# A change to a kernel

A Trainium2 kernel in Tile for eight cores. Each change is traced through the code before it is run; then its result is given, and at the end why.

## The inputs

From the reference program:

~~~python
D_MODEL = 1024
BATCH = 1
SEQ = 256
DEPTH = 2
HEAD_DIM = D_MODEL // 8
DILATED_CONFIGS = ((128, 1), (512, 4), (2048, 16))
N_GROUPS = len(DILATED_CONFIGS)
N_SLOT_HEADS = 4
N_ATTN_HEADS = N_GROUPS * N_SLOT_HEADS
QKV_WIDTH = 3 * N_ATTN_HEADS * HEAD_DIM
ATTN_WIDTH = N_SLOT_HEADS * HEAD_DIM
N_MEM = 256
N_MEM_HEADS = 4
MEM_WIDTH = N_MEM_HEADS * HEAD_DIM
N_FOURIER_GROUPS = 4
FOURIER_GROUP_DIM = HEAD_DIM
FOURIER_WIDTH = N_FOURIER_GROUPS * FOURIER_GROUP_DIM
MIX_WIDTH = ATTN_WIDTH + MEM_WIDTH
D_FF = ((8 * D_MODEL // 3 + 255) // 256) * 256
N_EXPERTS = 8
TOP_K = 2
D_FF_EXPERT = 7 * D_MODEL // 2
ALPHA = (2.0 * DEPTH) ** 0.25
BETA = (8.0 * DEPTH) ** -0.25
LN_EPS = 1e-5
NEG_INF = -1e30
N_EVEN = (DEPTH + 1) // 2
N_ODD = DEPTH // 2
kernel_name = "hybrid_dilated_fourier_memory_moe_encoder"
~~~

The reference program's inputs, by name, type and shape, before any split over the cores:

~~~text
x: bfloat16 [1, 256, 1024]
mem: bfloat16 [1, 256, 1024]
a_w_in: bfloat16 [1, 1024, 5120]
a_w_mem_kv: bfloat16 [1, 1024, 1024]
a_w_out: bfloat16 [1, 1024, 1024]
a_ln1_g: bfloat16 [1, 1024]
a_ln1_b: bfloat16 [1, 1024]
a_ffn_gate: bfloat16 [1, 1024, 2816]
a_ffn_up: bfloat16 [1, 1024, 2816]
a_ffn_down: bfloat16 [1, 2816, 1024]
a_ln2_g: bfloat16 [1, 1024]
a_ln2_b: bfloat16 [1, 1024]
b_w_in: bfloat16 [1, 1024, 1024]
b_fourier_g: bfloat16 [1, 4, 128]
b_w_mem_kv: bfloat16 [1, 1024, 1024]
b_w_out: bfloat16 [1, 1024, 1024]
b_ln1_g: bfloat16 [1, 1024]
b_ln1_b: bfloat16 [1, 1024]
b_router_w: bfloat16 [1, 1024, 8]
b_router_b: bfloat16 [1, 8]
b_moe_gate: bfloat16 [1, 8, 1024, 3584]
b_moe_up: bfloat16 [1, 8, 1024, 3584]
b_moe_down: bfloat16 [1, 8, 3584, 1024]
b_ln2_g: bfloat16 [1, 1024]
b_ln2_b: bfloat16 [1, 1024]
~~~

## The kernel

This version passes the check below. Parts that the changes do not touch are left out, as marked.

~~~python
import numpy as np
import concourse.bass as bass
from concourse import mybir
F32 = mybir.dt.float32
BF = mybir.dt.bfloat16
I32 = mybir.dt.int32
ALU = mybir.AluOpType
AF = mybir.ActivationFunctionType
AX = mybir.AxisListType
GROUPS = [list(range(8))]
ALL = ("core_a", "core_b", "hbm")
ALPHA = float(4.0 ** 0.25)
EPS = 1e-5
BIG = 1e34
def input_shard_spec():
    return {
        "a_ffn_gate": (None, None, ALL),
        "a_ffn_up": (None, None, ALL),
        "a_ffn_down": (None, ALL, None),
        "b_w_in": (None, None, ALL),
        "b_w_mem_kv": (None, None, ALL),
        "b_w_out": (None, ALL, None),
        "b_moe_gate": (None, ("core_a", "core_b"), None, "hbm"),
        "b_moe_up": (None, ("core_a", "core_b"), None, "hbm"),
        "b_moe_down": (None, ("core_a", "core_b"), "hbm", None),
    }
def _bf16(a):
    import ml_dtypes
    return np.ascontiguousarray(a).astype(ml_dtypes.bfloat16)
def _constants():
    p = np.arange(128)
    ident = np.eye(128, dtype=np.float32)
    ang = 2 * np.pi * np.outer(p, p) / 128
    cd = np.cos(ang) / np.sqrt(128.0)
    sd = np.sin(ang) / np.sqrt(128.0)
    common = np.concatenate([ident, cd, sd], axis=1)
    dil = ((64, 1), (64, 4), (64, 16))
    q = np.arange(256)
    core_b = np.zeros((8, 128, 512), np.float32)
    core_f = np.zeros((8, 128, 26), np.float32)
    slopes = np.exp2(-(np.arange(1, 13, dtype=np.float32) * np.float32(8.0 / 12)))
    for c in range(8):
        if c < 6:
            g, a = c // 2, c % 2
            side, d = dil[g]
            diff = q[None, :] - q[:, None]
            ok = (diff % d == 0) & (np.abs(diff) <= side * d)
            dm = np.where(ok, np.abs(diff), BIG)
            for h in range(2):
                sl = -slopes[g * 4 + 2 * a + h]
                hi = np.float32(_bf16(np.array([sl]))[0])
                core_f[c, :, h] = hi
                core_f[c, :, 20 + h] = sl - hi
            rel = [a, 2 + a, 4 + a]
        else:
            dm = np.zeros((256, 256))
            rel = [c]
        core_b[c, :, 0:512] = dm.reshape(2, 128, 256).transpose(1, 0, 2).reshape(128, 512)
        core_f[c, :, 2:10] = -1e30
        for r in rel:
            core_f[c, :, 2 + r] = 0.0
        core_f[c, 0:8, 10:18] = np.eye(8)
        core_f[c, c // 2 * 2, 18] = 1.0
        core_f[c, c // 2 * 2 + 1, 19] = 1.0
        core_f[c, :, 22] = p
        core_f[c, :, 23] = p + 128
        core_f[c, :, 24 + c // 4] = 1.0 if c >= 4 else np.sqrt(128.0) / 16.0
    odd = 2 * np.pi * np.outer(p, 2 * p + 1) / 256
    dft = np.concatenate([np.cos(odd), np.sin(odd)], axis=1) / np.sqrt(128.0)
    dist = np.concatenate([_bf16(core_b), core_f.view(_bf16(ident).dtype)], axis=2)
    return _bf16(common), np.ascontiguousarray(dist), _bf16(dft)
def kernel(tc, ins, outs):
    nc = tc.nc
    common_np, dist_np, dft_np = _constants()
    cst_common = nc.inline_tensor(common_np, name="cst_common")
    cst_dist = nc.inline_tensor(dist_np, name="cst_dist")
    cst_dft = nc.inline_tensor(dft_np, name="cst_dft")
    V, A, P, S, G = nc.vector, nc.scalar, nc.tensor, nc.sync, nc.gpsimd
    from contextlib import ExitStack
    with ExitStack() as es:
        ET = mybir.EngineType
        es.enter_context(tc.manual_schedule(engines={ET.SP, ET.Activation, ET.PE, ET.DVE}))
        keep = es.enter_context(tc.sbuf_pool(name="keep", bufs=1))
        psp = es.enter_context(tc.psum_pool(name="psp", bufs=4))
        def pbig(dt=F32):
            return psp.tile([128, 512 if dt == F32 else 1024], dt, tag="big", name="pbig")
        def ph(dt=F32):
            return psp.tile([128, 512 if dt == F32 else 1024], dt, tag="h", name="ph", bufs=3)
        warm_bank = [psp.tile([128, 512], F32, tag="w", name="warm", bufs=1)]
        zb = keep.tile([128, 512], BF, name="zb")
        V.memset(zb[:], 0.0)
        def warm(n):
            for _ in range(n):
                P.matmul(warm_bank[0][:], lhsT=zb[:, 0:128], rhs=zb[:], start=True, stop=True)
        cmn = keep.tile([128, 384], BF, name="cmn")
        cb = keep.tile([128, 564], BF, name="cb")
        cft = keep.tile([128, 256], BF, name="cft")
        cf = cb[:, 512:564].bitcast(F32)
        ident = cmn[:, 0:128]
        cd = cmn[:, 128:256]
        sd = cmn[:, 256:384]
        tri = keep.tile([128, 128], BF, name="tri")[:]
        iota_f = keep.tile([128, 256], BF, name="iota_f")[:]
        alphaI = keep.tile([128, 128], F32, name="alphaI")[:]
        BLK, XO = 24576, 6 * 24576 + 16384
        arena = es.enter_context(tc.sbuf_pool(name="arena", bufs=1))
        cur = {}
        def at(region, shape, dt, name):
            n = int(np.prod(shape[1:])) * (2 if dt == BF else 4)
            o = cur.get(region, region)
            cur[region] = o + (n + 31) // 32 * 32
            return arena.tile(shape, dt, name=name, offset=o)
        wg = [arena.tile([128, 8, 512], BF, name=f"wg{j}", offset=j * BLK) for j in range(4)]
        wu = [arena.tile([128, 8, 512], BF, name=f"wu{j}", offset=j * BLK + 8192) for j in range(4)]
        wd = [arena.tile([128, 4, 1024], BF, name=f"wd{j}", offset=j * BLK + 16384) for j in range(4)]
        R4, R5, R6, RX = 4 * BLK, 5 * BLK, 6 * BLK, XO + 8192
        xr = at(R4, [128, 2, 1024], BF, "xr")
        mr = at(R4, [128, 2, 1024], BF, "mr")
        wq = at(R4, [128, 8, 256], BF, "wq")
        wk = at(R4, [128, 8, 256], BF, "wk")
        wv = at(R4, [128, 8, 256], BF, "wv")
        wo = at(R5, [128, 2, 1024], BF, "wo")
        w2kv = at(R5, [128, 8, 128], BF, "w2kv")
        gr = at(R6, [18, 512], BF, "gr")
        fg = at(R6, [128, 8, 352], BF, "fg")
        fu = at(R6, [128, 8, 352], BF, "fu")
        fd = at(RX, [128, 3, 1024], BF, "fd")
        xin = ins["x"][0].rearrange("(t p) d -> p t d", p=128)
        S.dma_start(out=xr[:, 0, :], in_=xin[:, 0, :])
        S.dma_start(out=cmn[:, 0:128], in_=cst_common[:, 0:128])
        S.dma_start(out=xr[:, 1, :], in_=xin[:, 1, :])
        S.dma_start(out=mr[:], in_=ins["mem"][0].rearrange("(t p) d -> p t d", p=128))
        V.memset(gr[:], 0.0)
        G.iota(iota_f, pattern=[[1, 256]], base=0, channel_multiplier=0, allow_small_or_imprecise_dtypes=True)
        pid = nc.partition_id()
        ismem = nc.snap((pid + 2) // 8, min_val=0, max_val=1)
        par = nc.snap(pid % 2, min_val=0, max_val=1)
        grp = nc.snap(pid % 4, min_val=0, max_val=3)
        gb = keep.tile([128, 72], F32, name="gb")
        mean = keep.tile([128, 128], BF, name="mean")[:]
        xres = keep.tile([128, 8, 32], F32, name="xres")
        kvs = keep.tile([128, 256], BF, name="kvs")
        gsc = keep.tile([128, 2], F32, name="gsc")
        v2 = keep.tile([128, 2, 128], BF, name="v2")
        w2in = at(XO, [128, 8, 128], BF, "w2in")
        w2out = at(XO, [128, 1024], BF, "w2out")
        kvx = at(XO, [128, 8, 256], BF, "kvx")
        rw = keep.tile([128, 2, 32], BF, name="rw")
        rwf = keep.tile([128, 8, 8], F32, name="rwf")
        src = [keep.tile([128, 8, 4, 32], BF, name=f"src{k}") for k in range(2)]
        recv = [keep.tile([128, 8, 128], BF, name=f"recv{k}") for k in range(2)]
        evs = [keep.tile([128, 4, 256], BF, name=f"every{k}") for k in range(2)]
        every = [evs[b // 4][:, b % 4, :] for b in range(8)]
        lgx = keep.tile([8, 8, 32], F32, name="lgx")
        lgs = keep.tile([8, 32], F32, name="lgs")
        lgc = keep.tile([8, 1], F32, name="lgc")
        pay = [keep.tile([128, 4, 32], BF, name=f"pay{k}") for k in range(2)]
        zt = [keep.tile([128, 4, 32], F32, name=f"zt{k}") for k in range(2)]
        sq = [keep.tile([128, 4, 32], F32, name=f"sq{k}") for k in range(2)]
        zq = [[keep.tile([128, 4, 32], BF, name=f"zq{k}{q}") for q in range(2)] for k in range(2)]
        ms = keep.tile([128, 64], F32, name="ms")
        dgl = keep.tile([128, 8, 128], BF, name="dgl")
        tm = keep.tile([128, 64], F32, name="tm")
        onesb = keep.tile([128, 128], BF, name="onesb")
        epsc = keep.tile([128, 1], F32, name="epsc")
        SYNC = mybir.DependencyInfo(mybir.DependencyClass.Sync, mybir.DependencyReason.DATA)
        queue = []
        def pump(us, after):
            while queue and us > 0.3:
                if us < 0.6 and len(queue[0]) == 3:
                    queue[0:1] = queue[0][2]
                us -= queue[0][0]
                for d in queue.pop(0)[1]():
                    if after is not None:
                        tc.add_manual_dep(d.ins, after.ins.name, SYNC, reason="pace")
        def rsqrt(o, i):
            A.activation(out=o, in_=i, func=AF.Ln, bias=epsc[:, 0:1], scale=1.0)
            return A.activation(out=o, in_=o, func=AF.Exp, scale=-0.5)
        def table(silu):
            A.preload_act_table_set("silu_and_others" if silu else "natural_log_exp_and_others")
        table(False)
        def copy(eng, o, i):
            return A.activation(out=o, in_=i, func=AF.Copy) if eng is A else V.tensor_copy(o, i)
        def a2a():
            with tc.collective(replica_groups=GROUPS, shared_outs=[t[:] for t in recv], sems=2) as cc:
                incs = [cc.remote_dma_broadcast_einops(
                    recv[k][:], src[k][:].rearrange("p s b t -> p s (b t)"), remote_sem=cc.sems[k],
                    rearrange="R p S f -> S p R f") for k in range(2)]
                for k in range(2):
                    cc.wait_inc(cc.sems[k], incs[k], acquire=[recv[k][:]])
        def ag(dst, s, pat="R p f -> S p R f"):
            with tc.collective(replica_groups=GROUPS, shared_outs=[dst], sems=1) as cc:
                (sem,) = cc.sems
                inc = cc.remote_dma_broadcast_einops(dst, s, remote_sem=sem, repeat=pat)
                cc.wait_inc(sem, inc, acquire=[dst])
        def agx(*ahead):
            pairs = [(d[:], s_[:], "R p f -> S p R f") for d, s_ in ahead]
            pairs += [(evs[k][:].rearrange("p b (r t) -> p b r t", r=8), pay[k][:], "R p b t -> S p b R t")
                      for k in range(2)]
            outs_ = [d[:] for d, s_ in ahead] + [t[:] for t in evs]
            with tc.collective(replica_groups=GROUPS, shared_outs=outs_, sems=len(pairs)) as cc:
                incs = [cc.remote_dma_broadcast_einops(d, s_, remote_sem=cc.sems[i], repeat=pat)
                        for i, (d, s_, pat) in enumerate(pairs)]
                for i, inc in enumerate(incs):
                    cc.wait_inc(cc.sems[i], inc, acquire=[outs_[i]])
        rows = lambda w: w.rearrange("(h p c) f -> p h c f", p=128, c=4)
        cols = lambda ap, b: ap.rearrange("p (h f c) -> p h c f", f=128, c=4)[:, b // 4, b % 4, :]
        xflat = xres[:].rearrange("p b t -> p (b t)")
        def residual():
            ps = [pbig(), pbig()]
            for k in range(2):
                P.matmul(ps[k][:, 0:128], lhsT=alphaI, rhs=xflat[:, k * 128:(k + 1) * 128], start=True, stop=False,
                         skip_group_check=True)
            return ps
        def layernorm(ps, gi, bi, n=(0, 0, 0), router=False, last=False):
            z = [p[:, 0:128].rearrange("p (b t) -> p b t", b=4) for p in ps]
            pm = ph()
            flat = lambda ap: ap.rearrange("p b t -> p (b t)")
            for k in range(2):
                for r in range(8):
                    P.matmul(ps[k][:, 0:128], lhsT=ident, rhs=recv[k][:, r, :], start=False, stop=r == 7,
                             skip_group_check=True)
                A.activation(out=flat(zq[k][1][:]), in_=ps[k][:, 0:128], func=AF.Square)
                i = A.activation(out=flat(zq[k][0][:]), in_=ps[k][:, 0:128], func=AF.Copy)
            pump(n[0], i)
            for k in range(2):
                for q in (1, 0):
                    for b in range(4):
                        P.matmul(pm[:, q * 32:(q + 1) * 32], lhsT=mean, rhs=zq[k][q][:, b, :],
                                 start=k == 0 and q == 1 and b == 0, stop=k == 1 and b == 3, skip_group_check=True)
            i = V.tensor_copy(ms[:, 0:32], pm[:, 0:32])
            pump(n[1], i)
            bc = lambda ap: ap.unsqueeze(1).to_broadcast([128, 4, 32])
            bg = lambda k, i: gb[:, i * 8 + 4 * k:i * 8 + 4 * k + 4].unsqueeze(2).to_broadcast([128, 4, 32])
            V.tensor_tensor(out=tm[:, 0:32], in0=ms[:, 0:32], in1=ms[:, 0:32], op=ALU.mult)
            V.tensor_tensor(out=zt[0][:], in0=z[0], in1=bc(ms[:, 0:32]), op=ALU.subtract)
            i = V.tensor_tensor(out=tm[:, 32:64], in0=pm[:, 32:64], in1=tm[:, 0:32], op=ALU.subtract)
            pump(n[2], i)
            warm(4 if router else 7 if last else 0)
            rsqrt(tm[:, 0:32], tm[:, 32:64])
            V.tensor_tensor(out=zt[1][:], in0=z[1], in1=bc(ms[:, 0:32]), op=ALU.subtract)
            for k in range(2):
                V.tensor_tensor(out=sq[k][:], in0=zt[k][:], in1=bg(k, gi), op=ALU.mult)
            if router:
                psm = ph()
                for b in range(8):
                    P.matmul(psm[0:8, 32:64], lhsT=rwf[:, b, :], rhs=sq[b // 4][:, b % 4, :], start=b == 0, stop=b == 7)
            for k in range(2):
                V.tensor_tensor(out=zt[k][:], in0=sq[k][:], in1=bc(tm[:, 0:32]), op=ALU.mult)
            if router:
                V.tensor_tensor(out=lgs[:], in0=psm[0:8, 32:64], in1=tm[0:8, 0:32], op=ALU.mult)
            for k in range(2):
                i = V.tensor_tensor(out=pay[k][:], in0=zt[k][:], in1=bg(k, bi), op=ALU.add)
                if router and k == 0:
                    V.tensor_scalar(out=lgs[:], in0=lgs[:], scalar1=lgc[:, 0:1], scalar2=None, op0=ALU.add)
            if not last:
                for k in range(2):
                    V.tensor_tensor(out=xres[:, 4 * k:4 * k + 4, :], in0=zt[k][:], in1=bg(k, bi), op=ALU.add)
            return i
        def evac_y(j, ps):
            return copy(V if j % 2 == 0 else A,
                        src[j // 2][:, :, 2 * j % 4:2 * j % 4 + 2, :].rearrange("p s b t -> p b s t"),
                        ps[:].rearrange("p (b s t) -> p b s t", b=2, s=8))
        win = rows(ins["a_w_in"][0])
        wmk = ins["a_w_mem_kv"][0].rearrange("(p c) f -> p c f", p=128)
        own = lambda t, lo, hi: t[bass.ds(pid, 1), :, lo:hi].rearrange("o p f -> (o p) f")
        def either(t, a, b, between):
            i1 = [S.dma_start(out=t[:, 4 * h:4 * h + 4, :], in_=a[:, h], cond=pid < 6, bounds_check="skip_entire_dma")
                  for h in range(2)]
            between()
            i2 = S.dma_start(out=t, in_=b, cond=pid >= 6, bounds_check="skip_entire_dma")
            for i in i1:
                tc.declare_no_dep(i2.ins, i.ins, reason="only one of the two runs")
            return i1
        def reads(mm, load):
            for i in load:
                tc.add_manual_dep(mm.ins, i.ins.name, SYNC, reason="either load")
        for h in range(2):
            S.dma_start(out=wq[:, 4 * h:4 * h + 4, :], in_=win[:, h, :, bass.ds(pid * 256 + ismem * 3072, 256)])
        wk_a = either(wk[:], win[:, :, :, bass.ds(pid * 256 + 1536, 256)], wmk[:, :, bass.ds(par * 256, 256)],
                      lambda: S.dma_start(out=cb[:], in_=own(cst_dist, 0, 564)))
        wv_a = either(wv[:], win[:, :, :, bass.ds(pid * 256 + 3072, 256)], wmk[:, :, bass.ds(par * 256 + 512, 256)],
                      lambda: S.dma_start(out=wo[:], in_=ins["a_w_out"][
                          0, bass.ds(par * 256 + ismem * 512, 256), :].rearrange("(c p) d -> p c d", p=128)))
        V.memset(mean, 1.0 / 1024.0)
        V.memset(onesb[:], 1.0)
        V.memset(epsc[:], EPS)
        mg, mu = [[rows(ins[k][0, x]) for x in range(2)]
                  for k in ("b_moe_gate", "b_moe_up")]
        md = [ins["b_moe_down"][0, x].rearrange("(c p) d -> p c d", p=128) for x in range(2)]
        wkv = ins["b_w_mem_kv"][0].rearrange("(p c) f -> p c f", p=128)
        w2i = rows(ins["b_w_in"][0])
        def dma(out, in_, us):
            return us, lambda: [S.dma_start(out=out, in_=in_)]
        def halves(t, w):
            return [dma(t[:, 4 * h:4 * h + 4], w[:, h], 1.1) for h in range(2)]
        for i, k in enumerate(("a_ln1_g", "a_ln1_b", "a_ln2_g", "a_ln2_b", "b_ln1_g", "b_ln1_b", "b_ln2_g",
                               "b_ln2_b")):
            G.dma_start(out=gr[i * 2:(i + 1) * 2, :], in_=ins[k][0].rearrange("(c f) -> c f", f=512))
        G.dma_start(out=gr[16:17, 0:8], in_=ins["b_router_b"][:, :])
        G.dma_start(out=gr[17:18, 0:128], in_=ins["b_fourier_g"][0, bass.ds(grp, 1), :])
        queue += halves(fg, rows(ins["a_ffn_gate"][0]))
        queue += halves(fu, rows(ins["a_ffn_up"][0]))
        queue += [dma(w2kv[:, c:c + 4, :], wkv[:, c:c + 4, :], 0.4) for c in (0, 4)]
        queue += [dma(fd[:, i, :], ins["a_ffn_down"][0, i * 128:i * 128 + 128, :], 0.8) for i in range(2)]
        queue += [dma(fd[0:96, 2, :], ins["a_ffn_down"][0, 256:352, :], 0.6)]
        queue += [dma(cmn[:, 128:384], cst_common[:, 128:384], 0.2), dma(cft[:], cst_dft[:, :], 0.2)]
        queue += [dma(w2in[:, 4 * h:4 * h + 4], w2i[:, h], 0.4) for h in range(2)]
        queue += [dma(w2out[:], ins["b_w_out"][0], 0.75)]
        queue.append(dma(rw[:], ins["b_router_w"][0].rearrange("(h p c) e -> p h (c e)", h=2, c=4), 0.1))
        def block(j):
            q = []
            def whole(parts):
                q.append((0.8, lambda: [S.dma_start(out=o, in_=i) for o, i in parts(2)],
                          [(0.4, lambda k=k: [S.dma_start(out=o, in_=i) for o, i in parts(1)[k:k + 1]])
                           for k in range(2)]))
            for h in (2 * j, 2 * j + 1):
                o, i = h % 7 * 256, h % 2 * 256
                for t, w in ((wg, mg), (wu, mu)):
                    for k in range(2):
                        whole(lambda n, t=t, w=w, k=k, h=h, o=o, i=i: [
                            (t[j][:, 4 * k + c:4 * k + c + 2 * n, i:i + 256], w[h // 7][:, k, c:c + 2 * n, o:o + 256])
                            for c in range(0, 4, 2 * n)])
                if j < 6:
                    for f in (2 * h, 2 * h + 1):
                        whole(lambda n, f=f: [
                            (wd[j][:, f % 4, k:k + n * 512], md[f // 14][:, f % 14, k:k + n * 512])
                            for k in range(0, 1024, n * 512)])
            return q
        for j in range(4):
            queue += block(j)
        pump(5.2, None)
        warm(8)
        xmT = at(R5, [128, 2, 8, 256], BF, "xmT")
        def transposed(i, r):
            for t in range(2):
                for k in range(2):
                    pt = pbig(BF)
                    for c in range(4):
                        P.transpose(pt[:, c * 128:(c + 1) * 128], r[4 * k + c][:, t, :], ident)
                    copy(A if k else V, xmT[:, i, 4 * k:4 * k + 4, t * 128:(t + 1) * 128],
                         pt[:, 0:512].rearrange("p (c f) -> p c f", c=4))
        transposed(0, [xr[:].rearrange("p t (h f c) -> p t h c f", h=2, c=4)[:, :, b // 4, b % 4] for b in range(8)])
        warm(2)
        transposed(1, [mr[:].rearrange("p t (f c) -> p c t f", c=8)[:, c] for c in range(8)])
        V.tensor_scalar(out=alphaI, in0=ident, scalar1=ALPHA, scalar2=None, op0=ALU.mult)
        qT = at(R5, [128, 2, 256], BF, "qT")
        kT = at(R5, [128, 2, 256], BF, "kT")
# ... lines 349 to 356 left out
        for h in range(2):
            for i, c in ((0, h), (1, 20 + h)):
                V.tensor_scalar(out=dg[:, h, i, :], in0=ident, scalar1=cf[:, c:c + 1], scalar2=None, op0=ALU.mult)
        xkv = lambda c, lo, n: xmT[:, bass.ds(ismem, 1), c, lo:lo + n].rearrange("p o f -> p (o f)")
        for h in range(2):
            pk = ph()
            for c in range(8):
                reads(P.matmul(pk[:, 0:256], lhsT=wk[:, c, h * 128:(h + 1) * 128], rhs=xkv(c, 0, 256),
                               start=c == 0, stop=c == 7), wk_a)
            copy(V, kT[:, h, :], pk[:, 0:256])
        sc = [pbig() for _ in range(2)]
        for t in range(2):
            for h in range(2):
                for i in range(2):
                    P.matmul(sc[t][:, h * 256:(h + 1) * 256], lhsT=dg[:, h, i, :], rhs=cb[:, t * 256:(t + 1) * 256],
                             start=h == 0 and i == 0, stop=False, skip_group_check=True)
        pr = at(R5, [128, 2, 2, 256], BF, "pr")
        ml = at(R6, [128, 8], F32, "ml")
        nm = at(R6, [128, 4], F32, "nm")
        last = None
        for t in range(2):
            for h in range(2):
                P.matmul(sc[t][:, h * 256:(h + 1) * 256], lhsT=qT[:, h, t * 128:(t + 1) * 128], rhs=kT[:, h, :],
                         start=False, stop=True, skip_group_check=True)
            V.tensor_reduce(out=ml[:, t * 2:t * 2 + 2], in_=sc[t][:].rearrange("p (h k) -> p h k", h=2), axis=AX.X,
                            op=ALU.max)
            V.tensor_scalar(out=nm[:, t * 2:t * 2 + 2], in0=ml[:, t * 2:t * 2 + 2], scalar1=-1.0, scalar2=None,
                            op0=ALU.mult)
            for h in range(2):
                k = t * 2 + h
                last, prev = A.activation(out=pr[:, t, h, :], in_=sc[t][:, h * 256:(h + 1) * 256], func=AF.Exp,
                                    bias=nm[:, k:k + 1], scale=1.0, accum_out=ml[:, 4 + k:5 + k]), last
        V.tensor_copy(xres[:], xmT[:, 0, :, bass.ds(pid * 32, 32)])
        pv = ph()
        for t in range(2):
            for c in range(8):
                reads(P.matmul(pv[:, t * 256:(t + 1) * 256], lhsT=xkv(c, t * 128, 128), rhs=wv[:, c, :],
                               start=c == 0, stop=c == 7), wv_a)
        copy(A, vv[:].rearrange("p t f -> p (t f)"), pv[:])
        mlx = at(R6, [128, 8, 8], F32, "mlx")
# ... lines 397 to 399 left out
        for t in range(2):
            pt = ph(BF)
            for h in range(2):
                for kc in range(2):
                    o = (h * 2 + kc) * 128
                    P.transpose(pt[:, o:o + 128], pr[:, t, h, kc * 128:(kc + 1) * 128], ident)
            copy(V, prT[:, t].rearrange("p h k q -> p (h k q)"), pt[:, 0:512])
        po = pbig()
# ... lines 408 to 414 left out
        for c in range(4):
            P.transpose(pt[:, c * 18:c * 18 + 18], gr[:].rearrange("v (f c) -> v c f", c=4)[:, c, :], ident[0:18, 0:18])
        P.transpose(pt[:, 72:90], gr[:, 0:128], ident[0:18, 0:18])
        copy(A, gb[:, 0:64].rearrange("p (v c) -> p c v", c=4),
             pt[:, 0:72].rearrange("p (c v) -> p c v", c=4)[:, :, 0:16])
        copy(A, gb[:, 64:66], pt[:, 88:90])
        warm(6)
        mm = at(R6, [128, 8, 4], F32, "mm")
        V.tensor_tensor(out=mm[:], in0=mlx[:, :, 0:4], in1=cf[:, 2:10].unsqueeze(2).to_broadcast([128, 8, 4]),
                        op=ALU.add)
        mx = at(R6, [128, 4], F32, "mx")
        V.tensor_reduce(out=mx[:], in_=mm[:].rearrange("p r k -> p k r"), axis=AX.X, op=ALU.max)
        ee = at(R6, [128, 9, 4], F32, "ee")
        V.tensor_tensor(out=ee[:, 0:8, :], in0=mm[:], in1=mx[:].unsqueeze(1).to_broadcast([128, 8, 4]),
                        op=ALU.subtract)
        V.tensor_tensor(out=ee[:, 8, :], in0=ml[:, 0:4], in1=mx[:], op=ALU.subtract)
        A.activation(out=ee[:].rearrange("p r k -> p (r k)"), in_=ee[:].rearrange("p r k -> p (r k)"), func=AF.Exp)
        V.tensor_tensor(out=mm[:], in0=ee[:, 0:8, :], in1=mlx[:, :, 4:8], op=ALU.mult)
        V.tensor_reduce(out=mx[:], in_=mm[:].rearrange("p r k -> p k r"), axis=AX.X, op=ALU.add)
        V.reciprocal(mx[:], mx[:])
        hw = at(R6, [128, 4], F32, "hw")
        last = V.tensor_tensor(out=hw[:], in0=ee[:, 8, :], in1=mx[:], op=ALU.mult)
        pump(2.9, last)
        ob = at(R5, [128, 4, 128], BF, "ob")
        pt = ph(BF)
        for t in range(2):
            V.tensor_tensor(out=ob[:, 2 * t:2 * t + 2, :], in0=po[:, t * 256:(t + 1) * 256].rearrange("p (h d) -> p h d", h=2),
                            in1=hw[:, 2 * t:2 * t + 2].unsqueeze(2).to_broadcast([128, 2, 128]), op=ALU.mult)
            for h in range(2):
                o = h * 256 + t * 128
                P.transpose(pt[:, o:o + 128], ob[:, t * 2 + h, :], ident)
        oT = at(R6, [128, 2, 256], BF, "oT")
        copy(V, oT[:].rearrange("p h q -> p (h q)"), pt[:, 0:512])
        warm(1)
        for j in range(4):
            py = pbig()
            for i in range(2):
                for h in range(2):
                    b = 2 * j + i
                    P.matmul(py[:, i * 256:(i + 1) * 256], lhsT=cols(wo[:, h, :], b), rhs=oT[:, h, :],
                             start=h == 0, stop=h == 1)
            last = evac_y(j, py)
# ... lines 457 to 471 left out
        for f in range(3):
# ... lines 473 to 480 left out
            pump((3.2, 1.6, 1.6)[f], last)
            V.tensor_tensor(out=ha[0:m, f, :], in0=hs[0:m, f, :], in1=pg[0:m, 256:512], op=ALU.mult)
        pys = [pbig() for _ in range(4)]
        for part in ((0, 1), (2,)):
# ... lines 485 to 497 left out
        for t in range(2):
            P.transpose(pt[:, t * 128:(t + 1) * 128],
                        kvx[:, bass.ds(grp + 4, 1), t * 128:(t + 1) * 128].rearrange("p o m -> p (o m)"), ident)
        A.activation(out=v2[:].rearrange("p t f -> p (t f)"), in_=pt[:, 0:256], func=AF.Copy, scale=cf[:, 25:26])
        V.tensor_tensor(out=gsc[:, 0:1], in0=gb[:, 65:66], in1=cf[:, 24:25], op=ALU.mult)
        V.tensor_scalar(out=gsc[:, 1:2], in0=gsc[:, 0:1], scalar1=-1.0, scalar2=None, op0=ALU.mult)
        V.tensor_scalar(out=tri, in0=iota_f[:, 0:128], scalar1=cf[:, 22:23], scalar2=None, op0=ALU.is_gt)
        V.tensor_copy(rwf[:].rearrange("p b e -> p (b e)"), rw[:].rearrange("p h f -> p (h f)"))
        ps = residual()
        pc = ph()
        for b in range(8):
            P.matmul(pc[0:8, 0:1], lhsT=rwf[:, b, :], rhs=gb[:, 40 + b:41 + b], start=b == 0, stop=b == 7)
        V.tensor_tensor(out=lgc[:], in0=pc[0:8, 0:1], in1=gb[0:8, 64:65], op=ALU.add)
        last = layernorm(ps, 2, 3, n=(0.8, 0, 0.4))
        pump(4.8, last)
# ... lines 513 to 516 left out
        for j in (4, 5, 6):
            wg.append(arena.tile([128, 8, 512], BF, name=f"wg{j}", offset=j * BLK))
            wu.append(arena.tile([128, 8, 512], BF, name=f"wu{j}", offset=j * BLK + 8192))
            if j < 6:
                wd.append(arena.tile([128, 4, 1024], BF, name=f"wd{j}", offset=j * BLK + 16384))
# ... lines 522 to 535 left out
        for t in range(2):
            P.matmul(ps2[:, t * 256:(t + 1) * 256], lhsT=q2T[:, t * 128:(t + 1) * 128],
                     rhs=kvx[:, bass.ds(grp, 1), :].rearrange("p o m -> p (o m)"), start=True, stop=True)
        bs = at(RX, [128, 2, 6], F32, "bs")
        mv = at(RX, [128, 2, 2], F32, "mv")
# ... lines 541 to 550 left out
        rsqrt(rs[:], mv[:, :, 1])
        V.tensor_reduce(out=m2[:], in_=ps2[:].rearrange("p (t m) -> p t m", t=2), axis=AX.X, op=ALU.max)
        last = V.tensor_scalar(out=m2[:], in0=m2[:], scalar1=-1.0, scalar2=None, op0=ALU.mult)
        pump(1.6, last)
        for t in range(2):
            A.activation(out=p2e[:, t, :], in_=ps2[:, t * 256:(t + 1) * 256], func=AF.Exp, bias=m2[:, t:t + 1],
                         scale=1.0, accum_out=l2[:, t:t + 1])
            V.tensor_scalar(out=un[:, t, :], in0=pu[t][:, 0:128], scalar1=mv[:, t, 0:1], scalar2=rs[:, t:t + 1],
                            op0=ALU.subtract, op1=ALU.mult)
        V.tensor_tensor(out=us[:, 0, :], in0=un[:, 0, :], in1=un[:, 1, :], op=ALU.add)
        V.tensor_tensor(out=us[:, 1, :], in0=un[:, 0, :], in1=un[:, 1, :], op=ALU.subtract)
        p1 = ph()
        for t in range(2):
# ... lines 564 to 566 left out
        for t in range(2):
            last = V.tensor_scalar(out=p2n[:, t, :], in0=p2e[:, t, :], scalar1=l2[:, t:t + 1], scalar2=None,
                                   op0=ALU.mult)
        pump(0.8, last)
        tt = at(RX, [128, 2, 128, 2], BF, "tt")
# ... lines 572 to 577 left out
        for t in range(2):
            for kc in range(2):
                o = kc * 256 + t * 128
                P.transpose(pt[:, o:o + 128], p2n[:, t, kc * 128:(kc + 1) * 128], ident)
        p2T = at(RX, [128, 2, 256], BF, "p2T")
        copy(V, p2T[:].rearrange("p k q -> p (k q)"), pt[:, 0:512])
# ... lines 584 to 609 left out
        psn = psp.tile([128, 512], F32, tag="w", name="psn", bufs=1)
# ... lines 611 to 613 left out
        for t in range(2):
            P.matmul(psm[:, t * 10:(t + 1) * 10], lhsT=lgx[:, t * 4:(t + 1) * 4, :].rearrange("p r t -> p (r t)"),
                     rhs=cf[0:8, 10:20], start=True, stop=True)
        lg = psm[:, 0:20].rearrange("p (t e) -> p t e", t=2)
        mx8 = at(RX, [128, 2, 8], F32, "mx8")
        for t in range(2):
            V.max(out=mx8[:, t, :], in_=psm[:, t * 10:t * 10 + 8])
        mk = at(RX, [128, 2, 2], F32, "mk")
        mkb = at(RX, [128, 2, 2], BF, "mkb")
# ... lines 623 to 626 left out
        def tokens_first(k, t):
            pt = pbig(BF)
            for b in range(4):
                P.transpose(pt[:, b * 128:(b + 1) * 128], every[4 * k + b][:, t * 128:(t + 1) * 128], ident)
            pts.append(pt)
        for t in range(2):
# ... lines 633 to 644 left out
        ni = at(RX, [128, 2], I32, "ni")
        V.tensor_scalar(out=ni[:], in0=psn[:, 4:6], scalar1=1.0, scalar2=None, op0=ALU.max)
        copy(A, x3[0][:, 512:1024], pts[2][:, 0:512])
        sel = [at(RX, [128, 2, 256], BF, f"sel{x}") for x in range(2)]
        def select(x):
            for t in range(2):
                V.tensor_scalar(out=sel[x][:, t, :], in0=iota_f, scalar1=pos[:, 2 * t + x:2 * t + x + 1],
                                scalar2=mk[:, t, x:x + 1], op0=ALU.is_equal, op1=ALU.mult)
        SHP, REG = {}, {}
        ONE = {eng: eng.to_reg(1) for eng in (P, A, V)}
        PAIR = {eng: (eng.to_reg(256), eng.to_reg(2)) for eng in (A, V)}
        KINDS = {P: (0, 1, 2), A: (0, 2, 4), V: (0, 2, 4)}
        def size(x, i):
            for eng in (P, A, V):
                if i == 0:
                    REG[eng, x] = eng.value_load(ni[0:1, x:x + 1])
                k = KINDS[eng][i]
                n = REG[eng, x] if i == 0 else (REG[eng, x] - 1) // 128 * ((0, 128, 256, 512, 1024)[k] - 1) + 1
                SHP[eng, x, k] = eng.shape_register(3 * x + i)
                u = ONE[eng]
                pair = PAIR[eng] if i == 0 and eng is not P else (u, u)
                eng.move_shape([SHP[eng, x, k]], [[(u, n), pair, (u, u), (u, u)]])
        on = lambda eng, x, ap, k=0: ap.shape_from_register(SHP[eng, x, k])
        select(0)
        copy(A, x3[1][:, 512:1024], pts[3][:, 0:512])
# ... lines 670 to 672 left out
        xes = [[p[:, i, :] for p in ps_ for i in range(2)] for ps_ in xep]
        two = lambda ap: ap.rearrange("p (i f) -> p i f", i=2)
        def gather(x):
            pxs = [pbig() for _ in range(4)]
            for half, t in ((0, 0), (0, 1), (1, 0), (1, 1)):
                for b in range(4 * half, 4 * half + 4):
                    P.matmul(on(P, x, pxs[b // 2][:, b % 2 * 256:b % 2 * 256 + 256]),
                             lhsT=x3[t][:, b * 128:(b + 1) * 128], rhs=on(P, x, sel[x][:, t, :]),
                             start=t == 0 and b % 2 == 0, stop=t == 1, skip_group_check=True)
            for j in range(4):
                eng = A if j % 2 else V
                copy(eng, on(eng, x, xep[x][j]), on(eng, x, two(pxs[j][:])))
        gather(0)
        dd = at(RX, [128, 2, 3], F32, "dd")
        V.tensor_tensor(out=dd[:, :, 0:1], in0=mx8[:, :, 1:2], in1=mx8[:, :, 0:1], op=ALU.subtract)
        V.tensor_tensor(out=dd[:, :, 1:3], in0=lg[:, :, 8:10], in1=mx8[:, :, 0:1].to_broadcast([128, 2, 2]),
                        op=ALU.subtract)
        A.activation(out=dd[:].rearrange("p t e -> p (t e)"), in_=dd[:].rearrange("p t e -> p (t e)"), func=AF.Exp)
        table(True)
        select(1)
        gp = [psp.tile([128, 512], F32, tag="w", name="gp0", bufs=1), ph()]
# ... lines 694 to 702 left out
        def gates():
            V.tensor_scalar(out=rc[:], in0=dd[:, :, 0], scalar1=1.0, scalar2=None, op0=ALU.add)
            V.reciprocal(rc[:], rc[:])
            V.tensor_tensor(out=dd[:, :, 1:3], in0=dd[:, :, 1:3], in1=mk[:], op=ALU.mult)
            for i in range(2):
                G.tensor_copy(rb[:, i], mk[:, :, i:i + 1].to_broadcast([128, 2, 128]))
            V.tensor_tensor(out=we[:], in0=dd[:, :, 1:3], in1=rc[:].unsqueeze(2).to_broadcast([128, 2, 2]), op=ALU.mult)
            for i in range(2):
                G.tensor_copy(rb[:, 2 + i], we[:, :, i:i + 1].to_broadcast([128, 2, 128]))
        def scatter_weights(x, bank):
# ... lines 713 to 716 left out
            for t in range(2):
                P.matmul(bank[:, 256 + t * 128:384 + t * 128], lhsT=g[:, t, :], rhs=ident, start=False, stop=True,
                         skip_group_check=True)
            copy(A, ppw[:], bank[:])
            for s in range(2):
                G.tensor_scalar(out=swT[x][:, s, :], in0=ppw[:, 0:256], scalar1=cf[:, 22 + s:23 + s], scalar2=None,
                                op0=ALU.is_equal)
                G.tensor_tensor(out=swT[x][:, s, :], in0=swT[x][:, s, :], in1=ppw[:, 256:512], op=ALU.mult)
        yp = []
        def down(fs, j):
            for f in fs:
                w, x = wd[f // 4][:, f % 4, :], f // 14
                for b in (2 * j, 2 * j + 1):
                    P.matmul(on(P, x, yp[j][:, (b % 2) * 256:(b % 2) * 256 + 256]),
                             lhsT=w[:, b * 128:(b + 1) * 128], rhs=on(P, x, act[(f // 2) % 3][:, f % 2, :]),
                             start=f % 14 == 0 and b % 2 == 0, stop=f % 14 == 13, skip_group_check=True)
        yT = every
        def evac_yT(x, j):
            eng = A if j % 2 else V
            copy(eng, on(eng, x, evs[j // 2][:, j % 2 * 2:j % 2 * 2 + 2, :]), on(eng, x, two(yp[j][:])))
        def transpose_y(b, s, o):
            if s == 0:
                P.transpose(o, yT[b][:, 0:128], ident)
            else:
                P.matmul(on(P, 0, o, 1), lhsT=yT[b][:, 128:256], rhs=on(P, 0, ident, 1), start=True, stop=True,
                         is_transpose=True)
        yt = []
        def transposes_B():
            yt.extend([pbig() for _ in range(4)])
            for b in range(8):
                for s in range(2):
                    o, r = yt[b // 2][:, s * 256 + b % 2 * 128:s * 256 + b % 2 * 128 + 128], ident
                    if s == 1:
                        o, r = on(P, 1, o, 1), on(P, 1, r, 1)
                    P.matmul(o, lhsT=yT[b][:, s * 128:s * 128 + 128], rhs=r, start=b % 2 == 0 and s == 0, stop=False,
                             skip_group_check=True)
        def down_slots(f, js):
            for j in js:
                for s in range(2):
                    o, r = yt[j][:, s * 256:s * 256 + 256], wd[f // 4][:, f % 4, j * 256:(j + 1) * 256]
                    if s == 1:
                        o, r = on(P, 1, o, 2), on(P, 1, r, 2)
                    P.matmul(o, lhsT=act[(f // 2) % 3][:, f % 2, s * 128:s * 128 + 128], rhs=r, start=False,
                             stop=f == 27, skip_group_check=True)
        def evac_slots(js):
            for j in js:
                eng = A if j % 2 else V
                copy(eng, yy[1][:, 0, j * 256:(j + 1) * 256], yt[j][:, 0:256])
                copy(eng, on(eng, 1, yy[1][:, 1, j * 256:(j + 1) * 256], 2), on(eng, 1, yt[j][:, 256:512], 2))
        yy = [xe[:].rearrange("p b f -> p (b f)").rearrange("p (t f) -> p t f", t=2)]
        def scatter(x, j, py):
            for i in range(2):
                b = 2 * j + i
                for s in range(2):
                    o, r = py[:, i * 256:(i + 1) * 256], swT[x][:, s, :]
                    if s == 1:
                        o, r = on(P, x, o, 2), on(P, x, r, 2)
                    P.matmul(o, lhsT=cols(yy[x][:, s, :], b), rhs=r, start=x == 0 and i == 0 and s == 0,
                             stop=x == 1 and s == 1, skip_group_check=True)
        def transposes_A():
            for s, bank in ((0, gp[1]), (1, up[1])):
                pt = bank[:].bitcast(BF)
                for b in range(8):
                    transpose_y(b, s, pt[:, b * 128:(b + 1) * 128])
                if s == 0:
                    copy(V, yy[0][:, 0, 0:512], pt[:, 0:512])
                    copy(A, yy[0][:, 0, 512:1024], pt[:, 512:1024])
                else:
                    copy(A, on(A, 0, yy[0][:, 1, :], 4), on(A, 0, pt, 4))
        IDLE = P.shape_register(8)
        for it in range(14):
# ... lines 788 to 828 left out
            if it == 2:
                wd.append(arena.tile([128, 4, 1024], BF, name="wd6", offset=0))
# ... lines 831 to 835 left out
            if it == 6:
                yyB = arena.tile([128, 2, 1024], BF, name="yyB", offset=BLK)
# ... lines 838 to 855 left out
        for j, py in enumerate((gp[0], up[0], gp[1], up[1])):
# ... lines 857 to 861 left out
        warm_bank[0] = psp.tile([128, 512], F32, tag="w", name="warm2", bufs=1)
        g7b = arena.tile([128, 8, 32], BF, name="g7b", offset=2 * BLK + 4096)
        brow = [arena.tile([32, 512], BF, name=f"brow{k}", offset=2 * BLK + 4608 + k * 1024) for k in range(2)]
# ... lines 865 to 891 left out
        def centre(k):
            V.tensor_tensor(out=pay[k][:], in0=ps[k][:, 0:128].rearrange("p (b t) -> p b t", b=4),
                            in1=ms[:, 0:32].unsqueeze(1).to_broadcast([128, 4, 32]), op=ALU.subtract)
        V.tensor_copy(tm[0:32, 1:3], st[0:32, 0:2])
        centre(0)
        V.scalar_tensor_tensor(out=rs, in0=tm[0:32, 1:2], scalar=tm[0:32, 1:2], in1=tm[0:32, 2:3],
                               op0=ALU.mult, op1=ALU.subtract)
# ... lines 899 to 901 left out
        fin = [arena.tile([32, 512], BF, name=f"fin{k}", offset=2 * BLK + k * 1024) for k in range(2)]
        allf = [arena.tile([32, 8, 512], BF, name=f"allf{k}", offset=BLK + k * 8192) for k in range(2)]
# ... lines 904 to 921 left out
~~~

## The check

Each version is built for the chip and then run in the instruction-level simulator with its race detector on. The run must end, and the outputs must be finite and agree with the reference within bounds. A version can fail by a data race, a semaphore race, a deadlock, NaN or inf, wrong values, a read of memory that it has not written, or a refusal by the build. The simulator fills memory that was never written with NaN and refuses most reads of bytes that still belong to an earlier tile. Tile gives a tile its slot at its first write; tiles of one tag take their slots in the order in which the code first writes them, while other ready work may be reordered; a deadlock over slots is found when the kernel is built.

## Change 1, to the kernel above

~~~diff
--- before.py
+++ after.py
@@ -34,18 +34,12 @@
     cd = np.cos(ang) / np.sqrt(128.0)
     sd = np.sin(ang) / np.sqrt(128.0)
     common = np.concatenate([ident, cd, sd], axis=1)
-    dil = ((64, 1), (64, 4), (64, 16))
-    q = np.arange(256)
-    core_b = np.zeros((8, 128, 512), np.float32)
-    core_f = np.zeros((8, 128, 26), np.float32)
+    core_f = np.zeros((8, 128, 30), np.float32)
     slopes = np.exp2(-(np.arange(1, 13, dtype=np.float32) * np.float32(8.0 / 12)))
     for c in range(8):
         if c < 6:
             g, a = c // 2, c % 2
-            side, d = dil[g]
-            diff = q[None, :] - q[:, None]
-            ok = (diff % d == 0) & (np.abs(diff) <= side * d)
-            dm = np.where(ok, np.abs(diff), BIG)
+            core_f[c, :, 26], core_f[c, :, 27], core_f[c, :, 28] = 4.0 ** -g, 4 ** g, 64 * 4 ** g
             for h in range(2):
                 sl = -slopes[g * 4 + 2 * a + h]
                 hi = np.float32(_bf16(np.array([sl]))[0])
@@ -53,9 +47,8 @@
                 core_f[c, :, 20 + h] = sl - hi
             rel = [a, 2 + a, 4 + a]
         else:
-            dm = np.zeros((256, 256))
+            core_f[c, :, 26:28] = 1.0
             rel = [c]
-        core_b[c, :, 0:512] = dm.reshape(2, 128, 256).transpose(1, 0, 2).reshape(128, 512)
         core_f[c, :, 2:10] = -1e30
         for r in rel:
             core_f[c, :, 2 + r] = 0.0
@@ -67,13 +60,12 @@
         core_f[c, :, 24 + c // 4] = 1.0 if c >= 4 else np.sqrt(128.0) / 16.0
     odd = 2 * np.pi * np.outer(p, 2 * p + 1) / 256
     dft = np.concatenate([np.cos(odd), np.sin(odd)], axis=1) / np.sqrt(128.0)
-    dist = np.concatenate([_bf16(core_b), core_f.view(_bf16(ident).dtype)], axis=2)
-    return _bf16(common), np.ascontiguousarray(dist), _bf16(dft)
+    return _bf16(common), core_f, _bf16(dft)
 def kernel(tc, ins, outs):
     nc = tc.nc
-    common_np, dist_np, dft_np = _constants()
+    common_np, core_np, dft_np = _constants()
     cst_common = nc.inline_tensor(common_np, name="cst_common")
-    cst_dist = nc.inline_tensor(dist_np, name="cst_dist")
+    cst_core = nc.inline_tensor(core_np, name="cst_core")
     cst_dft = nc.inline_tensor(dft_np, name="cst_dft")
     V, A, P, S, G = nc.vector, nc.scalar, nc.tensor, nc.sync, nc.gpsimd
     from contextlib import ExitStack
@@ -93,9 +85,9 @@
             for _ in range(n):
                 P.matmul(warm_bank[0][:], lhsT=zb[:, 0:128], rhs=zb[:], start=True, stop=True)
         cmn = keep.tile([128, 384], BF, name="cmn")
-        cb = keep.tile([128, 564], BF, name="cb")
+        cb = keep.tile([128, 512], BF, name="cb")
+        cf = keep.tile([128, 30], F32, name="cf")[:]
         cft = keep.tile([128, 256], BF, name="cft")
-        cf = cb[:, 512:564].bitcast(F32)
         ident = cmn[:, 0:128]
         cd = cmn[:, 128:256]
         sd = cmn[:, 256:384]
@@ -129,13 +121,14 @@
         S.dma_start(out=xr[:, 0, :], in_=xin[:, 0, :])
         S.dma_start(out=cmn[:, 0:128], in_=cst_common[:, 0:128])
         S.dma_start(out=xr[:, 1, :], in_=xin[:, 1, :])
-        S.dma_start(out=mr[:], in_=ins["mem"][0].rearrange("(t p) d -> p t d", p=128))
         V.memset(gr[:], 0.0)
         G.iota(iota_f, pattern=[[1, 256]], base=0, channel_multiplier=0, allow_small_or_imprecise_dtypes=True)
         pid = nc.partition_id()
         ismem = nc.snap((pid + 2) // 8, min_val=0, max_val=1)
         par = nc.snap(pid % 2, min_val=0, max_val=1)
         grp = nc.snap(pid % 4, min_val=0, max_val=3)
+        S.dma_start(out=cf, in_=cst_core[bass.ds(pid, 1), :, :].rearrange("o p f -> (o p) f"))
+        S.dma_start(out=mr[:], in_=ins["mem"][0].rearrange("(t p) d -> p t d", p=128))
         gb = keep.tile([128, 72], F32, name="gb")
         mean = keep.tile([128, 128], BF, name="mean")[:]
         xres = keep.tile([128, 8, 32], F32, name="xres")
@@ -263,28 +256,36 @@
                         ps[:].rearrange("p (b s t) -> p b s t", b=2, s=8))
         win = rows(ins["a_w_in"][0])
         wmk = ins["a_w_mem_kv"][0].rearrange("(p c) f -> p c f", p=128)
-        own = lambda t, lo, hi: t[bass.ds(pid, 1), :, lo:hi].rearrange("o p f -> (o p) f")
-        def either(t, a, b, between):
-            i1 = [S.dma_start(out=t[:, 4 * h:4 * h + 4, :], in_=a[:, h], cond=pid < 6, bounds_check="skip_entire_dma")
-                  for h in range(2)]
-            between()
-            i2 = S.dma_start(out=t, in_=b, cond=pid >= 6, bounds_check="skip_entire_dma")
-            for i in i1:
-                tc.declare_no_dep(i2.ins, i.ins, reason="only one of the two runs")
-            return i1
+        def either(*loads):
+            firsts = [[S.dma_start(out=t[:, 4 * h:4 * h + 4, :], in_=a[:, h], cond=pid < 6, bounds_check="skip_entire_dma")
+                       for h in range(2)] for t, a, b in loads]
+            for (t, a, b), first in zip(loads, firsts):
+                i2 = S.dma_start(out=t, in_=b, cond=pid >= 6, bounds_check="skip_entire_dma")
+                for i in first:
+                    tc.declare_no_dep(i2.ins, i.ins, reason="only one of the two runs")
+            return firsts
         def reads(mm, load):
             for i in load:
                 tc.add_manual_dep(mm.ins, i.ins.name, SYNC, reason="either load")
         for h in range(2):
             S.dma_start(out=wq[:, 4 * h:4 * h + 4, :], in_=win[:, h, :, bass.ds(pid * 256 + ismem * 3072, 256)])
-        wk_a = either(wk[:], win[:, :, :, bass.ds(pid * 256 + 1536, 256)], wmk[:, :, bass.ds(par * 256, 256)],
-                      lambda: S.dma_start(out=cb[:], in_=own(cst_dist, 0, 564)))
-        wv_a = either(wv[:], win[:, :, :, bass.ds(pid * 256 + 3072, 256)], wmk[:, :, bass.ds(par * 256 + 512, 256)],
-                      lambda: S.dma_start(out=wo[:], in_=ins["a_w_out"][
-                          0, bass.ds(par * 256 + ismem * 512, 256), :].rearrange("(c p) d -> p c d", p=128)))
+        wk_a, wv_a = either((wk[:], win[:, :, :, bass.ds(pid * 256 + 1536, 256)], wmk[:, :, bass.ds(par * 256, 256)]),
+                            (wv[:], win[:, :, :, bass.ds(pid * 256 + 3072, 256)],
+                             wmk[:, :, bass.ds(par * 256 + 512, 256)]))
+        S.dma_start(out=wo[:], in_=ins["a_w_out"][
+            0, bass.ds(par * 256 + ismem * 512, 256), :].rearrange("(c p) d -> p c d", p=128))
         V.memset(mean, 1.0 / 1024.0)
         V.memset(onesb[:], 1.0)
         V.memset(epsc[:], EPS)
+        far = dgl[:].rearrange("p b f -> p (b f)").bitcast(F32)
+        G.iota(cb[:].rearrange("p (t k) -> p t k", t=2), pattern=[[-128, 2], [1, 256]], base=0, channel_multiplier=-1,
+               allow_small_or_imprecise_dtypes=True)
+        V.scalar_tensor_tensor(out=cb[:], in0=cb[:], scalar=-1.0, in1=cb[:], op0=ALU.mult, op1=ALU.max)
+        V.tensor_scalar(out=far, in0=cb[:], scalar1=cf[:, 26:27], scalar2=1.5 * 2.0 ** 23, op0=ALU.mult, op1=ALU.add)
+        V.tensor_scalar(out=far, in0=far, scalar1=1.5 * 2.0 ** 23, scalar2=cf[:, 27:28], op0=ALU.subtract, op1=ALU.mult)
+        V.tensor_tensor(out=far, in0=far, in1=cb[:], op=ALU.is_equal)
+        V.scalar_tensor_tensor(out=far, in0=cb[:], scalar=cf[:, 28:29], in1=far, op0=ALU.is_gt, op1=ALU.is_ge)
+        V.scalar_tensor_tensor(out=cb[:], in0=far, scalar=BIG, in1=cb[:], op0=ALU.mult, op1=ALU.max)
         mg, mu = [[rows(ins[k][0, x]) for x in range(2)]
                   for k in ("b_moe_gate", "b_moe_up")]
         md = [ins["b_moe_down"][0, x].rearrange("(c p) d -> p c d", p=128) for x in range(2)]
~~~

### Trace

1. The hunks in order.
   - `_constants`: `core_b`, `dil` and `q` go. `core_f` becomes (8, 128, 30), with columns 26, 27 and 28 holding 4^-g, 4^g and 64·4^g. Cores 6 and 7 get 1.0 in columns 26 and 27.
   - The return value and `cst_dist` become `core_np` and `cst_core`, in fp32.
   - `cb` shrinks from 564 to 512 bf16. `cf` becomes its own [128, 30] fp32 tile.
   - The `mr` load moves after the `pid` registers, behind a new `cf` load on the SP queue.
   - `either` takes several loads: all first loads, then all second loads. `own` goes, and the `wo` load follows.
   - New code: one Pool iota into `cb`, and six Vector instructions over `cb`, `far` (a view of `dgl`) and `cf`. No PSUM bank or hand-made semaphore is touched.

2. Space. The old `cb` was 564·2 = 1128 bytes. The new `cb` is 1024 bytes and `cf` is 30·4 = 120, together 1144. Growth is 16 bytes before padding, so no sum is needed.

3. Columns of `core_f`. Older readers use 0:2, 2:10, 10:18, 18, 19, 20, 21, 22, 23, 24 and 25, and `24 + c // 4` reaches 25 at most. Columns 26 to 28 are therefore free, and 29 is unused. The array is float32 and the tile is F32, so the SP load casts nothing, which an HWDGE load could not do. The slice `cst_core[bass.ds(pid, 1), :, :]` gives [128, 30], the shape of `cf`, and `pid` is defined above it.

4. Who writes `cf` before its first read? The first reader in code order is `V.tensor_scalar(out=far, in0=cb[:], scalar1=cf[:, 26:27], ...)`, and the `cf` load precedes it in the text, so Tile records the read-after-write. Later readers (`dg`, `tri`, `mm`, `v2`, `gsc`, `swT`, the fp32 matmul with `cf[0:8, 10:20]`) use the same name with the same column meaning.

5. Does the iota equal the removed table? The old element at row t·128+p, column k came from k − (128t + p). The pattern `[[-128, 2], [1, 256]]` with `channel_multiplier=-1` gives −128t + k − p.
   - t=0, p=0, k=255 gives 255. t=1, p=127, k=0 gives −255. t=1, p=3, k=131 gives 0.
   - All magnitudes are at most 255, exact in bf16's 8 significant bits. The flag `allow_small_or_imprecise_dtypes=True` is given, as for `iota_f`.
   - The layout (t, k) in 512 columns matches the later `cb[:, t * 256:(t + 1) * 256]`.

6. The absolute value: `in0=cb, scalar=-1.0, op0=mult, op1=max` gives max(−x, x). Output and inputs have the same addresses and dtype, so no shifted overlap arises.

7. The view `far`: `dgl` is [128, 8, 128] bf16, 2048 bytes per partition, so the bitcast gives [128, 512] fp32, the same count as `cb[:]`. The start is the tile's start, so 4-byte alignment holds for a slot padded to 32 bytes. Other uses of `dgl` are in omitted lines. They name the same tile, so Tile orders them against `far` by access history.

8. The rounding trick for g=1 (columns 0.25, 4, 256).
   - d=8: 2 + 12582912 is exact; subtracting gives 2, times 4 gives 8, which equals `cb`, so 1.
   - d=6: 1.5 + 12582912 lies halfway, since the spacing at 1.5·2^23 is 1, and rounds to an integer. The result is 4 or 8, never 6, so 0.
   - g=2, d=255: 15.9375 rounds to 16, giving 256 ≠ 255, so 0.
   - g=0: column 26 is 1, always equal.
   The intermediate is stored in fp32 between the two instructions, so the rounding really occurs. The Trainium skill's page on the Vector engine gives fp32 internal compute. Scalars mix one [P, 1] fp32 pointer and one fp32 immediate, which that page allows.

9. The mask: `(cb is_gt cf[28]) is_ge far`.
   - Multiple and in range: 0 ≥ 1, giving 0.
   - Multiple and out of range (g=0, d=65): 1 ≥ 1, giving 1. d=64: 64 > 64 is false, giving 0, as the old `<=`.
   - Not a multiple: anything ≥ 0, giving 1.
   So `far` is 1 exactly where the old table had `BIG`. Then max(far·1e34, d) gives d or 1e34, and 1e34 is finite in bf16 as before.

10. Question: cores 6 and 7 set only `26:28`, so column 28 stays 0. Does this break them? There `far` is 1 for every d > 0, so `cb` is 1e34 off the diagonal, where it was 0. The readers multiply it by `dg`, made from `cf` columns 0, 1, 20 and 21, which are written only under `c < 6`. `dg` is thus all zero and 0·1e34 = 0, with no infinity to turn into NaN. The scores of those cores gain 0, as before.

11. Legality of operands. The Pool iota writes SBUF only. Each Vector instruction has at most two SBUF tensors, all starting at partition 0, so the different-quadrant condition of the Vector hang rule is not met. bf16 and fp32 inputs mix, and each is converted on load.

12. Ordering across engines. Pool writes `cb`, then Vector reads it: a tracked dependency. Vector's consecutive in-place steps are read-after-write on one engine, where the Trainium skill warns that a drain is not a data fence. Tile generates the semaphores, and every step names the tile `cb` or `dgl` through its own view, so the dependency is visible. The PE reads of `cb` in `sc` follow the last Vector write in code.

13. Can Vector's fixed order deadlock? Its chain waits on the iota and the `cf` load. The iota has no earlier reader of `cb` to wait for. The `cf` load sits fourth on SP, behind three plain loads with no waits on Vector. Both complete, and the `transposed` copies follow.

14. `either`. For wk: two halves under `pid < 6`, later the whole under `pid >= 6`, with `declare_no_dep` for each pair; wv likewise. The zip pairs each `first` with its own tuple, and `return firsts` unpacks into `wk_a` and `wv_a` in order. `reads(...)` still adds the dependency on the halves, and the matmul's normal dependency is on the whole load. Removing `between` removes no wait: the moved loads write `cb` (no longer loaded) and `wo`. `wo` is still loaded before `cols(wo[:, h, :], b)`.

15. Moved `mr` load: `mr` is first read in `transposed(1, ...)`, well below. No remaining printed line uses `own`, `dist_np` or `cst_dist`. Omitted lines could name them, but that cannot be seen.

16. Weighing. No printed line gives a fault. The riskiest new access is `far` over `dgl`, together with column 28 left at 0 on the memory cores. The first is closed by the shared tile name and the equal 2048 bytes, the second by the zero `dg`. The forecast is that the computed mask equals the old table wherever it matters and the version passes.

Verdict before the run: it passes the check (chance of passing: 86 in 100).

### Result

The version passed the check.

## Why change 1 passed

A near version deadlocked:

~~~text
concourse.bass_interp.DeadlockException: Deadlock detected!
Tile dist_152 (needed by I-155, InstIota from kernel.py::131) is waiting for a slot of tag 'offset=147456 bytes=2048 bufs=1 align_bytes=32' of pool 'arena' (bufs=1); live tiles on the bytes of that tag's free slots: gr_134.
Tile pbig_336 (needed by I-337, InstMatmult from kernel.py::341) is waiting for a slot of tag 'big' of pool 'psp' (bufs=4); all of that tag's slots are held by pbig_292, pbig_304, pbig_318, pbig_330.
If the tiles on a line above must be live at the same time, raise bufs= for their tag or give some of them another tag.
[cut]
~~~

From that version to this one (the hunks that bear on the fault; 4 others are left out):

~~~diff
--- before.py
+++ after.py
@@ -287,4 +278,13 @@
         V.memset(onesb[:], 1.0)
         V.memset(epsc[:], EPS)
+        far = dgl[:].rearrange("p b f -> p (b f)").bitcast(F32)
+        G.iota(cb[:].rearrange("p (t k) -> p t k", t=2), pattern=[[-128, 2], [1, 256]], base=0, channel_multiplier=-1,
+               allow_small_or_imprecise_dtypes=True)
+        V.scalar_tensor_tensor(out=cb[:], in0=cb[:], scalar=-1.0, in1=cb[:], op0=ALU.mult, op1=ALU.max)
+        V.tensor_scalar(out=far, in0=cb[:], scalar1=cf[:, 26:27], scalar2=1.5 * 2.0 ** 23, op0=ALU.mult, op1=ALU.add)
+        V.tensor_scalar(out=far, in0=far, scalar1=1.5 * 2.0 ** 23, scalar2=cf[:, 27:28], op0=ALU.subtract, op1=ALU.mult)
+        V.tensor_tensor(out=far, in0=far, in1=cb[:], op=ALU.is_equal)
+        V.scalar_tensor_tensor(out=far, in0=cb[:], scalar=cf[:, 28:29], in1=far, op0=ALU.is_gt, op1=ALU.is_ge)
+        V.scalar_tensor_tensor(out=cb[:], in0=far, scalar=BIG, in1=cb[:], op0=ALU.mult, op1=ALU.max)
         mg, mu = [[rows(ins[k][0, x]) for x in range(2)]
                   for k in ("b_moe_gate", "b_moe_up")]
~~~

The easiest place to break was the scratch memory for the distance table. By the message, the near version put it in an arena tile `dist` of 2048 bytes at offset 147456. That is 6·24576, which is also `R6`, where `gr` begins. `gr` is already written by `V.memset(gr[:], 0.0)` and is read much later by the transposes into `pt`. The message says exactly this: `dist_152`, needed by the iota, waits for the slot at offset=147456 with bufs=1, and the live tile there is `gr_134`. The iota waits for the release of `gr`, whose transposes into `pt` come after the `transposed` calls in the fixed order of PE. The second line likely closes the circle: PE stops at `pbig_336` before it reaches those transposes, since the four held `big` slots wait for copies on Vector, which stand behind the Vector instructions that need the iota.

The new scratch takes no arena bytes. The iota writes into `cb` itself, and `far = dgl[:].rearrange("p b f -> p (b f)").bitcast(F32)` is a view of a `keep` tile with its own slot: 8·128·2 = 2048 bytes, equal to 512·4. No new tile needs a slot that a live tile holds. The rule, from the message: a tile at an occupied arena offset waits until the tile there is released.

The arithmetic also holds: on cores 0 to 5 the mask gives `BIG` exactly off the dilation grid or beyond 64·4^g.

On a chip. No chip run of this version is shown, and a pass in the simulator leaves that open.

The trace in hindsight. The forecast was right. Steps 7 and 16 decided it: `far` as a same-size view of `dgl`, ordered through one tile name. They argued from access history and size; the slot question that the near version failed on was not put, and step 13 tested only waits on the iota and the `cf` load.

Recounted: 0.25·6 = 1.5 rounds to an even or odd integer, and 4 or 8 differs from 6; 255/16 = 15.9375 rounds to 16, giving 256; 2048 bytes match.

Step 7 rested on left-out lines for the other uses of `dgl`, and step 15 for `own` and `cst_dist`; the pass settles both. It also settles, in the simulator only, the rounding through 1.5·2^23 and the zero `dg` on cores 6 and 7.

To carry over. When a change adds scratch at a fixed arena offset, list the tiles already written at those bytes and check that their last reads do not depend on the new scratch; a view of a tile with its own slot, of equal byte size and used later, needs no such release.
